# A change to a kernel

A Trainium2 kernel in Tile. Each change is traced through the code before it is run; then its result is given, and at the end why.

## The inputs

From the reference program:

~~~python
D_MODEL = 1024
BATCH = 1
SEQ = 1024
DEPTH = 1
GRID_W = 64
CTX_LEN = 256
D_FOURIER = 256
FOURIER_GROUPS = 4
D_CONV = 256
CONV_WIDTH = 31
N_NA_HEADS = 8
NA_HEAD_DIM = 64
D_NA = N_NA_HEADS * NA_HEAD_DIM
WIN_ROWS = 8
WIN_COLS = 16
QKV_START = D_FOURIER + 2 * D_CONV
KV_START = QKV_START + D_NA
D_IN = QKV_START + 3 * D_NA
D_MIX = D_FOURIER + D_CONV + D_NA
D_FF = 4 * D_MODEL
N_MOD = 6
RMS_EPS = 1e-6
LN_EPS = 1e-5
HEAD_DIM = 64
POOL_WIDTH = D_MODEL // 4
POOL_WINDOWS = (2, 4, 8, 16)
POOL_GROUPS = len(POOL_WINDOWS)
POOL_GROUP_DIM = POOL_WIDTH // POOL_GROUPS
ATTN_WIDTH = D_MODEL - POOL_WIDTH
ATTN_HEADS = ATTN_WIDTH // HEAD_DIM
DILATION_CFG = ((128, 1), (512, 4), (2048, 16))
N_DIL = len(DILATION_CFG)
HEADS_PER_DIL = ATTN_HEADS // N_DIL
ATTN_OUT_WIDTH = HEADS_PER_DIL * HEAD_DIM
IN_PROJ_WIDTH = POOL_WIDTH + 3 * ATTN_WIDTH
OUT_PROJ_WIDTH = POOL_WIDTH + ATTN_OUT_WIDTH
ROT_DIM = HEAD_DIM // 4
ROPE_THETA = 500000.0
D_FF_2 = 11 * D_MODEL // 4
def setup_inputs(seed=0):
    out = dict(first_inputs(seed))
    for name, value in second_inputs(seed + 1).items():
        if name != "x":
            out[name + "_2"] = value
    return out
def setup_inputs(seed=0):
    import zlib
    import numpy as np
    out = dict(_drawn_inputs(seed))
    spreads = {}
    factors = {'norm1_g': 2.893,
     'conv_dw_b': 8.0,
     'conv_norm_g': 4.961,
     'conv_norm_b': 23.723,
     'conv_pw_b': 8.0,
     'na_rpb': 8.0,
     'b_pool_2': 5.262,
     'conv_b_2': 8.0}
    for name, (base, spread) in spreads.items():
        noise = np.random.default_rng([zlib.crc32(name.encode()), seed]).standard_normal(out[name].shape)
        drawn = base * np.exp(spread * noise) if base else spread * noise
        out[name] = __import__('jax').numpy.asarray(drawn.astype(out[name].dtype))
    for name, factor in factors.items():
        out[name] = (out[name] * factor).astype(out[name].dtype)
    return out
~~~

## The kernel

This version passes the check below. Parts that the changes do not touch are left out, as marked.

~~~python
from contextlib import ExitStack
import numpy as np
import concourse.bass as bass
import concourse.tile as tile
from concourse import mybir
F32 = mybir.dt.float32
F32R = mybir.dt.float32r
I32 = mybir.dt.int32
AF = mybir.ActivationFunctionType
ALU = mybir.AluOpType
AX = mybir.AxisListType
PSUM = bass.MemoryType.PSUM
DRAM = bass.MemoryType.DRAM
P = 128
S = 1024
D = 1024
KT = 8
H = 512
NCTX = 256
# ... lines 20 to 37 left out
def _tw(w):
    k, m = w.shape
    return np.ascontiguousarray(
        w.reshape(k // P, P, m // P, P).transpose(2, 1, 0, 3).reshape(m // P, P, k)
    )
def _nw(w, cols):
    k, m = w.shape
    a = w.reshape(k // 256, 2, P, m // cols, cols).transpose(3, 0, 2, 1, 4)
    return np.ascontiguousarray(a.reshape(m // cols, k // 256, P, 2 * cols))
def _kw(w, kc, mc):
    k, m = w.shape
    a = w.reshape(k // (kc * P), kc, P, m // mc, mc).transpose(0, 3, 2, 1, 4)
    return np.ascontiguousarray(a.reshape(k // (kc * P), m // mc, P, kc * mc))
def shape_constants():
    n = np.arange(512, dtype=np.float64)
# ... lines 53 to 55 left out
    dft = dft.reshape(2, 2, 4, P, 512).transpose(0, 2, 3, 1, 4).reshape(2, 4, P, 1024)
    m = np.arange(64, dtype=np.float64)
    a64 = 2.0 * np.pi * np.mod(np.outer(m, m), 64) / 64.0
    blk = np.zeros((2, P, P))
    for g in range(2):
        blk[0, 64 * g:64 * g + 64, 64 * g:64 * g + 64] = np.cos(a64)
        blk[1, 64 * g:64 * g + 64, 64 * g:64 * g + 64] = np.sin(a64)
    rowm = np.full((8, 16, 2, 12), 1.0e30)
    colm = np.full((8, 16, 3, 32), 1.0e30)
    for rh in range(2):
        for b in range(8):
            r = 8 * rh + b
            r0 = min(max(r - 4, 0), 8) - 4 * rh
            rowm[b, :, rh, r0:r0 + 8] = 0.0
    for ct, (qc, kc) in enumerate([(0, 0), (16, 8), (48, 32)]):
        for i in range(16):
            c = qc + i
            c0 = min(max(c - 8, 0), 48) - kc
            colm[:, i, ct, c0:c0 + 16] = 0.0
# ... lines 75 to 92 stand in the diff
    }
def prepare(i):
    a = {k: np.asarray(v) for k, v in i.items()}
    out = dict(shape_constants())
    out["xT"] = np.ascontiguousarray(a["x"][0].T.reshape(KT, P, 2, H).transpose(2, 1, 0, 3).reshape(2, P, KT * H))
    out["pos"] = np.ascontiguousarray(a["positions_2"][0].reshape(KT, P).T)
    out["ctxT"] = np.ascontiguousarray(
        a["ctx"][0].T.reshape(KT, P, NCTX).transpose(1, 0, 2).reshape(P, KT * NCTX))
    vec = []
    for n, w in VECS:
        v = a[n]
        if n == "conv_dw_w":
            v = np.ascontiguousarray(v[0].reshape(31, 2, P).transpose(2, 1, 0)).reshape(P, 62)
        elif n == "conv_w_2":
            v = np.ascontiguousarray(v[0].reshape(3, 22, P).transpose(2, 0, 1)).reshape(P, 66)
        else:
            v = _cols(v)
        vec.append(v)
    out["vec"] = np.ascontiguousarray(np.concatenate(vec, axis=1))
    out["ada"] = _nw(a["ada_w"][0], 512)
    out["ada2"] = _nw(a["w_ada_2"][0], 512)
    out["w_in_t"] = _tw(np.ascontiguousarray(a["w_in"][0][:, :1792]))
    out["w_in_v"] = _nw(np.ascontiguousarray(a["w_in"][0][:, 1792:]), 512)
    out["w_fourier"] = np.ascontiguousarray(a["w_fourier"][0].reshape(2, P, 256))
    out["conv_pw"] = _tw(a["conv_pw_w"][0])
    r = np.zeros((8, RPB_HEAD), a["na_rpb"].dtype)
    rv = np.zeros((8, 15, 32), a["na_rpb"].dtype)
    rv[:, :, :31] = a["na_rpb"][0]
    r[:, RPB_PAD:RPB_PAD + 480] = rv.reshape(8, 480)
# ... lines 122 to 127 left out
    qkv = np.ascontiguousarray(w[:, 256:]).reshape(D, 3, 3, 256).transpose(0, 2, 1, 3).reshape(D, 9 * 256)
    out["w_qkv2"] = _kw(np.ascontiguousarray(qkv), 4, 256)
    wp = np.zeros((2, P, P), a["w_pool_2"].dtype)
# ... lines 131 to 138 left out
def body(tc, A, stop=99, dbg=None):
    with ExitStack() as es:
        _body(tc, tc.nc, A, es, stop, dbg or {})
def _body(tc, nc, A, es, stop, dbg):
    def pool(name, bufs=1, space=None, side=None, st=None):
        kw = {}
        if space is not None:
            kw["space"] = space
        if side is not None:
            kw["side"] = side
        if space is not DRAM:
            kw["reuse_waits"] = "tile"
        return (st or es).enter_context(tc.tile_pool(name=name, bufs=bufs, **kw))
    E = {}
    def mmt():
        return E["mm"].tile([P, H], F32, tag="mm", name="mm")
    def auxt():
        return E["aux"].tile([P, H], F32, tag=E["auxtag"], name="aux")
    def banks(st, n_mm, n_aux):
        E["mm"] = pool("psmm", bufs=n_mm, space=PSUM, st=st)
        E["aux"] = pool("psaux", bufs=n_aux, space=PSUM, st=st) if n_aux else E["mm"]
        E["auxtag"] = "aux" if n_aux else "mm"
    dma = nc.sync.dma_start
# ... lines 162 to 164 left out
    pl = nc.gpsimd
    mm = nc.tensor.matmul
    def f(t):
        return t.bitcast(F32)
    def flat(t):
        n = len(t.shape) - 1
        names = " ".join("abcde"[:n])
        return t.rearrange(f"p {names} -> p ({names})") if n > 1 else t
    dram = pool("dram", space=DRAM)
    const = pool("const")
    acts = pool("acts")
    tmp = pool("tmp", bufs=2)
# ... lines 177 to 179 left out
    def V(name):
        o, w = VOFF[name]
        return vec[:, o:o + w]
    AH = acts.tile([P, KT, S], F32R, name="AH")
    AL = acts.tile([P, KT, S], F32R, name="AL")
    def atile(k, h):
        return AH[:, k, h * H:(h + 1) * H], AL[:, k, h * H:(h + 1) * H]
    def half(h, ks=range(KT)):
        return [atile(k, h) for k in ks]
    cst = const.tile([P, NC], F32, name="cst")
    ident = cst[:, 0:P]
# ... lines 191 to 196 left out
    col_d = const.tile([P, 1], F32, name="col_d")
# ... lines 198 to 200 left out
    mod2 = const.tile([P, 48], F32, name="mod2")
# ... lines 202 to 205 left out
        pl.tensor_scalar(out=h, in0=r, scalar1=1.0, scalar2=0.0, op0=ALU.mult, op1=ALU.add)
        E["lo"].tensor_tensor(out=l, in0=r, in1=f(h), op=ALU.subtract)
    E["lo"] = pl
    class Weights:
        def __init__(self, st, bufs_raw=3, bufs=4):
            self.raw = pool("wraw", bufs=bufs_raw, st=st)
            self.sp = pool("wsp", bufs=bufs, st=st)
        def load(self, src, width=1024):
            r = self.raw.tile([P, width], F32, tag="wr", name="wr")
            dma(r, src)
            h = self.sp.tile([P, width], F32R, tag="wh", name="wh")
            l = self.sp.tile([P, width], F32R, tag="wl", name="wl")
            split(h, l, r)
            return h, l
    W = Weights(es, 2, 4)
    def mm3(ps, wh, wl, xh, xl, start, stop_):
        mm(ps, wh, xh, start=start, stop=False)
        mm(ps, wh, xl, start=False, stop=False)
        E["last"] = mm(ps, wl, xh, start=False, stop=stop_)
    def mods_acc(src, g, v, wpool, apool=None):
        accs = [(apool or stg).tile([P, H], F32, tag=z, name="macc", bufs=2) for z in ("kh", "kl")]
# ... lines 227 to 236 left out
        pl.tensor_tensor(out=accs[0], in0=accs[0], in1=accs[1], op=ALU.add)
# ... lines 238 to 245 left out
    def mods_two(g, wpool):
# ... lines 247 to 253 left out
        row = tmp.tile([P, H], F32, tag="t2", name="mrow", bufs=3)
        act(row[0:2, :], ps[0:2, :], AF.Copy)
        pt = auxt()
# ... lines 257 to 259 left out
        for v, dst in enumerate((mod, modc)):
            dve.tensor_tensor(out=dst[:, 4 * g:4 * g + 4], in0=pv_[:, v], in1=V("ada_b")[:, 4 * g:4 * g + 4],
                              op=ALU.add)
    def rstd_core(v, nb):
        q = tmp.tile([P, 2, 4], F32, tag="rq", name="rq")
        y, t = q[:, 0, :nb], q[:, 1, :nb]
        act(t, v, AF.Sqrt)
        dve.reciprocal(out=y, in_=t)
        dve.scalar_tensor_tensor(out=t, in0=v, scalar=-0.5, in1=y, op0=ALU.mult, op1=ALU.mult)
        dve.tensor_tensor(out=t, in0=t, in1=y, op=ALU.mult)
        dve.scalar_tensor_tensor(out=y, in0=t, scalar=1.5, in1=y, op0=ALU.add, op1=ALU.mult)
        return y
    def spread(y, nb, w):
        dg = tmp.tile([P, H], F32, tag="t2", name="dg", bufs=3)
        for b in range(nb):
            dve.tensor_scalar(out=dg[:, b * P:(b + 1) * P], in0=ident, scalar1=y[:, b:b + 1], scalar2=None,
                              op0=ALU.mult)
        pr = auxt()[:, :w]
        i_ = mm(pr, ones, dg[:, :w], start=True, stop=True)
        return pr, i_
    def colsum(accs, col, w, eps):
        nb = w // P
# ... lines 282 to 288 left out
    def rstd_of(accs, col, eps, w=H):
        v, nb, _ = colsum(accs, col, w, eps)
        return spread(rstd_core(v, nb), nb, w)[0]
    class SumSq:
        def __init__(self, w=H, tag="nacc", pool_=None, engs=(0,)):
            self.accs = {e: (pool_ or tmp).tile([P, H], F32, tag=f"{tag}{e}", name=tag)[:, :w] for e in engs}
            self.seen = set()
            self.n = 0
            self.w = w
            self.engs = engs
        def add(self, x, scale=None):
            kw = {} if scale is None else {"scale": scale}
            e = self.engs[self.n % len(self.engs)]
            acc = self.accs[e]
            if e not in self.seen:
                act(acc, x, AF.Square, **kw)
                self.seen.add(e)
            else:
                sq = tmp.tile([P, H], F32, tag="t2", name="nsq", bufs=3)[:, :self.w]
                act(sq, x, AF.Square, **kw)
                (dve, pl)[e].tensor_tensor(out=acc, in0=acc, in1=sq, op=ALU.add)
            self.n += 1
        def all(self):
            return list(self.accs.values())
    def modnorm(x, r, a, sh, hi, lo, w=H):
        u = tmp.tile([P, H], F32, tag="t2", name="nu", bufs=3)[:, :w]
        dve.scalar_tensor_tensor(out=u, in0=x, scalar=a, in1=r, op0=ALU.mult, op1=ALU.mult)
        act(hi, u, AF.Identity, bias=sh)
        dve.scalar_tensor_tensor(out=lo, in0=u, scalar=sh, in1=f(hi), op0=ALU.add, op1=ALU.subtract)
    def scales(dst, m_, o, g):
        for k in range(KT):
            dve.scalar_tensor_tensor(out=dst[:, k:k + 1], in0=m_[:, o + k:o + k + 1], scalar=1.0,
                                     in1=g[:, k:k + 1], op0=ALU.add, op1=ALU.mult)
    def dbg_act(name, ks=range(KT), fix=None):
        if name in dbg:
            for h in range(2):
                for k in ks:
                    hi, lo = atile(k, h)
                    t = tmp.tile([P, H], F32, name="dt", tag="t2", bufs=3)
                    if fix and fix(k):
                        a_, b_ = fix(k)
# ... lines 330 to 345 left out
    XS = dram.tile([KT, P, S], F32, name="XS")
    a1 = const.tile([P, 2, KT], F32, name="a1")
    def proj_t(wh, wl, xt, nk=KT, n=H):
        p_ = mmt()[:, :n]
# ... lines 350 to 355 left out
    with ExitStack() as sa:
# ... lines 357 to 369 left out
        with ExitStack() as sx:
# ... lines 371 to 373 left out
            def norm1(h):
# ... lines 375 to 378 left out
                ss = SumSq(engs=(0, 1))
# ... lines 380 to 388 left out
            for q in range(2):
                for g in (2 + q, q):
                    mods_two(g, aw)
                ks = range(4 * q, 4 * q + 4)
# ... lines 393 to 418 left out
        def q_proj(pr, ps=None):
            wq = W.load(A["w_in_t"][6 + pr])
            for h in range(2):
                p_ = ps.tile([P, H], F32, tag="fill", name="fill") if ps else mmt()
# ... lines 423 to 439 left out
            u0 = tmp.tile([P, H], F32, tag="t2", name="u0", bufs=3)
# ... lines 441 to 443 left out
                us = tmp.tile([P, H], F32, tag="t2", name="us", bufs=3)
# ... lines 445 to 453 left out
        with ExitStack() as sx:
            cx = pool("cxp", side="right", st=sx).tile([P, KT, NCTX], F32, name="cx")
            dma(flat(cx), A["ctxT"])
            ss = SumSq(NCTX, engs=(0, 1))
# ... lines 458 to 510 left out
        for ct in range(2):
# ... lines 512 to 517 left out
        def conv_tail():
# ... lines 519 to 535 left out
            for h in range(2):
                v_, nb, i_ = colsum([vp[:, ct, hs[h]] for ct in range(2)], col_c, H, 1.0e-5)
# ... lines 538 to 560 left out
        for _ in q_proj(0):
# ... lines 562 to 576 left out
        for _ in tail:
# ... lines 578 to 583 left out
        with ExitStack() as sb:
# ... lines 585 to 587 left out
            obank = psm.tile([P, H], F32, name="obank", bufs=1)
# ... lines 589 to 598 left out
            def load_head(hd):
                pr, e = divmod(hd, 2)
                rows = slice(64 * e, 64 * e + 64)
                qs = b2.tile([P, 8, P], F32R, tag="qs", name="qs")
                ks = b2.tile([P, 16, 64], F32R, tag="ks", name="ks")
# ... lines 604 to 619 left out
            live = {}
            den = {}
            def qk(n):
                hd, t = divmod(n, 8)
                rh, c = divmod(t, 4)
                qs, ks, kl, kcs, kcl, vw, vx = heads[hd]
                c0 = (0, 8, 24, 32)[c]
                r0 = 4 * rh
                s_ = psm.tile([P, 1024], F32, tag="s", name="s", bufs=3)
                cb, sl_ = s_[:, 256:512], s_[:, 512:896]
# ... lines 630 to 636 left out
                st_ = b2.tile([P, 1], F32, tag="st", name="st", bufs=4)
# ... lines 638 to 642 left out
            def tr(n):
                s_, p_, vw, vx = live[n]
                tp = s_[:, 256:896].rearrange("p (a b) -> p a b", a=5)
                pt = b2.tile([P, 5, P], F32, tag="pt", name="pt")
# ... lines 647 to 651 left out
            def pv(n):
# ... lines 653 to 655 left out
                pt, vw, vx = live.pop(n)
                o_ = obank[:, c * 64:c * 64 + 64]
# ... lines 658 to 667 left out
            def emit_o(pr, rh):
                kh, kl = hilo()
                for j in range(2):
                    tp = obank[:, 256:512]
# ... lines 672 to 683 left out
            fill = fillers()
# ... lines 685 to 759 left out
    if "mix" in dbg:
        for h in range(2):
            for k in range(KT):
                hi, lo = atile(k, h)
# ... lines 764 to 766 left out
                t2 = tmp.tile([P, H], F32, name="dt", tag="t2", bufs=3)
# ... lines 768 to 774 left out
    def group(wt_pairs, acts_, nk, n=H):
        p_ = mmt()[:, :n]
# ... lines 777 to 783 left out
    def rope_tables(rp):
        pi_ = rp.tile([P, KT], I32, name="posi")
        dma(pi_, A["pos"])
# ... lines 787 to 789 left out
        a_ = rp.tile([P, KT, 8], F32, name="ang")
        for t in range(KT):
            dve.tensor_scalar(out=a_[:, t], in0=invf, scalar1=pf[:, t:t + 1], scalar2=None, op0=ALU.mult)
        c_, parts = 2.0 * np.pi, []
        for _ in range(4):
            e_ = np.floor(np.log2(c_)) - 11
            q_ = np.floor(c_ / 2.0 ** e_) * 2.0 ** e_
            parts.append(float(q_))
# ... lines 798 to 802 left out
        for i in range(3):
            dve.tensor_scalar(out=k_, in0=a_, scalar1=float(1.0 / (2.0 * np.pi)), scalar2=None, op0=ALU.mult)
            if i < 2:
                dve.tensor_copy(out=ki, in_=k_)
                dve.tensor_copy(out=k_, in_=ki)
            else:
                dve.tensor_scalar(out=k_, in0=k_, scalar1=12582912.0, scalar2=None, op0=ALU.add)
                dve.tensor_scalar(out=k_, in0=k_, scalar1=-12582912.0, scalar2=None, op0=ALU.add)
            dve.tensor_copy(out=kr, in_=k_)
            dve.tensor_tensor(out=kl, in0=k_, in1=f(kr), op=ALU.subtract)
            for p_ in parts:
                for z in (f(kr), kl):
                    dve.scalar_tensor_tensor(out=a_, in0=z, scalar=-p_, in1=a_, op0=ALU.mult, op1=ALU.add)
        dve.tensor_scalar(out=a_, in0=a_, scalar1=3.1415925, scalar2=-3.1415925, op0=ALU.min, op1=ALU.max)
        act(sin, a_, AF.Sin)
        dve.scalar_tensor_tensor(out=k_, in0=a_, scalar=-1.0, in1=a_, op0=ALU.mult, op1=ALU.max)
# ... lines 819 to 825 stand in the diff
        for h in range(2):
            dma(flat(X[:, h]), A["xT"][h])
        with ExitStack() as sb:
            banks(sb, 6, 2)
            ct_ = pool("ctmp", st=sb)
            with ExitStack() as sr:
                rope_tables(pool("rope", side="right", st=sr))
            hh = pool("hh", bufs=9, st=sb)
            def norm2(h, ss):
                r = rstd_of(ss.all(), col_d, 1.0e-6)
                for k in range(KT):
                    modnorm(X[:, h, k], r, a2[:, 0, k:k + 1], mod[:, 24 + k:25 + k], *atile(k, h))
            sums = [SumSq(), SumSq()]
            order = (2, 3, 4, 5, 6, 7, 0, 1)
            for mp in range(4):
                ws = [W.load(A["w_out"][2 * mp + j]) for j in range(2)]
                mods(A["ada"], 6 + mp, 0, mod, V("ada_b"), W.raw)
                if mp == 3:
                    scales(a2[:, 0], mod, 32, V("norm2_g"))
                for h in range(2):
                    for j in range(2):
                        m = 2 * mp + j
                        tc_ = tcols(ws[j], KT)
                        p_ = group([tc_[k] for k in order],
                                   [[mview(k, z) for z in atile(k, h)] for k in order], KT)
                        dve.scalar_tensor_tensor(out=X[:, h, m], in0=p_, scalar=mod[:, 16 + m:17 + m],
                                                 in1=X[:, h, m], op0=ALU.mult, op1=ALU.add)
                        sums[h].add(X[:, h, m])
                    if mp == 3:
                        norm2(h, sums[h])
            if "x1" in dbg:
                for h in range(2):
                    for k in range(KT):
                        dma(dbg["x1"][k * P:(k + 1) * P, h * H:(h + 1) * H], X[:, h, k])
# ... lines 860 to 862 left out
            def up1(ms):
                ws = [W.load(A["w1"][m]) for m in ms]
                for h in range(2):
                    for m, w in zip(ms, ws):
                        p_ = group(tcols(w, KT), half(h), KT)
                        r = tmp.tile([P, H], F32, tag="t2", name="r", bufs=3)
                        act(r, p_, AF.Relu)
                        s = ct_.tile([P, H], F32, tag="hs", name="hs")
                        pl.tensor_tensor(out=s, in0=r, in1=r, op=ALU.mult)
                        a_ = hh.tile([P, H], F32R, tag="hh", name="hh")
                        b_ = hh.tile([P, H], F32R, tag="hl", name="hl")
                        act(a_, r, AF.Square)
                        dve.tensor_tensor(out=b_, in0=s, in1=f(a_), op=ALU.subtract)
                        hid[m, h] = (a_, b_)
            def down1(c, last):
                ws = []
                for mp in range(4):
                    ws.append(W.load(A["w2"][c, mp]))
                    if not last:
                        for h in range(2):
                            down_m(c, mp, ws[mp], h)
                if last:
                    for h in range(2):
                        for mp in range(4):
                            down_m(c, mp, ws[mp], h)
                        finish1(h)
            def down_m(c, mp, w, h):
                for j in range(2):
                    m = 2 * mp + j
                    p_ = group([(w[0][:, k * 256 + j * P:k * 256 + (j + 1) * P],
                                 w[1][:, k * 256 + j * P:k * 256 + (j + 1) * P]) for k in range(4)],
                               [hid[4 * c + k, h] for k in range(4)], 4)
                    dve.scalar_tensor_tensor(out=X[:, h, m], in0=p_, scalar=mod[:, 40 + m:41 + m],
                                             in1=X[:, h, m], op0=ALU.mult, op1=ALU.add)
                    if c == 7:
                        fsum[h][0].add(X[:, h, m])
                        fsum[h][1].add(X[:, h, m], scale=V("final_norm_g")[:, m:m + 1])
            fsum = [[SumSq(), SumSq(tag=f"nacc2{h}", pool_=ct_, engs=(1,))] for h in range(2)]
# ... lines 901 to 918 stand in the diff
            for g in (10, 11):
                mods(A["ada"], g, 0, mod, V("ada_b"), W.raw)
            for c in range(8):
                if c < 7:
                    up1((4 * c + 4,))
                if c < 6:
                    mods(A["ada2"], 2 * c, 2, mod2, V("b_ada_2"), W.raw)
                if c == 2:
                    scales(a2[:, 1], mod2, 8, V("g_pre_mix_2"))
                    dve.tensor_tensor(out=a2[:, 1], in0=a2[:, 1], in1=V("final_norm_g"), op=ALU.mult)
                down1(c, c == 7)
                if c < 7:
                    up1((4 * c + 5,))
                    if c < 6:
                        mods(A["ada2"], 2 * c + 1, 2, mod2, V("b_ada_2"), W.raw)
                    up1((4 * c + 6, 4 * c + 7))
    dbg_act("h2")
# ... lines 936 to 947 stand in the diff
            if g == 1:
                b, r = divmod(t, 4)
                return slice(512 * b + r, 512 * b + r + 4 * 127 + 1, 4)
            return slice(t, t + 8 * 127 + 1, 8)
        def keys(g, t):
            if g == 0 and t > 0:
                return slice((t - 1) * P, (t + 1) * P), 2
# ... lines 955 to 988 stand in the diff
                    xh, xl = AH[:, k, sl], AL[:, k, sl]
                    wh, wl = (z[:, (k % 4) * 256:(k % 4 + 1) * 256] for z in wq[w_][k // 4])
                    mm(p_, xh, wh, start=(k == 0), stop=False)
                    mm(p_, xh, wl, start=False, stop=False)
                    mm(p_, xl, wh, start=False, stop=(k == KT - 1))
                if len(pend) > 1 or (pend and w_ == 2):
                    trans()
                if w_ == 2:
# ... lines 997 to 1085 stand in the diff
                dve.tensor_tensor(out=s_[:, g:g + 1], in0=q[:, 1 + g:2 + g], in1=d_[g], op=ALU.mult)
# ... lines 1087 to 1105 stand in the diff
            for j in range(2):
                nc.tensor.transpose(tp[:, j * P:(j + 1) * P], flat(acc)[:, j * P:(j + 1) * P], ident)
            src = tp[:, 0:256].rearrange("p (a b) -> p a b", a=2)
# ... lines 1109 to 1129 stand in the diff
            full, top = slice(0, P), slice(64, P)
            B, C = bc[:, 0], bc[:, 1]
            for ct in range(2):
                dbl(B, u[:, ct], 1, full)
                if ct == 0:
                    dbl(C, B, 2, top)
                else:
                    dbl(C, B, 2, full)
# ... lines 1138 to 1218 stand in the diff
    with ExitStack() as sf:
        banks(sf, 6, 2)
        yp = pool("yp", st=sf)
        Y = yp.tile([P, 2, KT, H], F32, name="Y3")
        gp = pool("gp", bufs=2, st=sf)
        hp = pool("hp", bufs=6, st=sf)
        cw = V("conv_w_2")
        cb = V("conv_b_2")
        hid = {}
        def up2(js):
            ws = [(W.load(A["w_up"][j]), W.load(A["w_up"][22 + j])) for j in js]
            Gs = []
            for j in js:
                G = gp.tile([P, 2 + S], F32, tag="G", name="G")
                pl.memset(G[:, 0:2], 0.0)
                Gs.append(G)
            for h in range(2):
                for j, (wg, wv), G in zip(js, ws, Gs):
                    p_ = group(tcols(wg, KT), half(h), KT)
                    act(G[:, 2 + h * H:2 + (h + 1) * H], p_, AF.Copy)
                    C = gp.tile([P, H], F32, tag="C", name="C", bufs=2)
                    act(C, p_, AF.Identity, scale=cw[:, 44 + j:45 + j], bias=cb[:, j:j + 1])
# ... lines 1241 to 1247 left out
                    a_ = hp.tile([P, H], F32R, tag="hh", name="hh")
                    b_ = hp.tile([P, H], F32R, tag="hl", name="hl")
                    act(a_, C, AF.Copy)
                    dve.tensor_tensor(out=b_, in0=C, in1=f(a_), op=ALU.subtract)
                    hid[j, h] = (a_, b_)
        def down_m(c, w, m, h):
            o_ = (m % 4) * P
# ... lines 1255 to 1276 left out
        def down2(c):
            ws = [W.load(A["w_down"][c, q]) for q in range(2)]
# ... lines 1279 to 1298 left out
def kernel(**inputs):
# ... lines 1300 to 1302 left out
    arrays, A = {}, {}
    for name, a in prepare(inputs).items():
        arrays[f"in_{name}_dram"] = a
        A[name] = nc.dram_tensor(f"in_{name}_dram", a.shape, mybir.dt.from_np(a.dtype), kind="ExternalInput").ap()
    A["out"] = nc.dram_tensor("out_0_dram", OUT, F32, kind="ExternalOutput").ap()
# ... lines 1308 to 1311 left out
~~~

## The check

Each version is built for the chip and then run in the instruction-level simulator with its race detector on. The run must end, and the outputs must be finite and agree with the reference within bounds. A version can fail by a data race, a semaphore race, a deadlock, NaN or inf, wrong values, a read of memory that it has not written, or a refusal by the build. The simulator fills memory that was never written with NaN and refuses most reads of bytes that still belong to an earlier tile. Tile gives a tile its slot at its first write; tiles of one tag take their slots in the order in which the code first writes them, while other ready work may be reordered; a deadlock over slots is found when the kernel is built. The race detector takes semaphore waits and drains, with what follows from them, as order. Queue order serves between TensorE's matmuls and transposes, except in the row-tile case below; on another engine it does not order a compute instruction's write after an earlier compute instruction's read, whatever the distance. It also counts as data races, when nothing orders them, two engines on one PSUM bank and 32-partition quadrant, reads included; two matmuls from different row tiles of one tiling mode into one bank and quadrant; and two Pool instructions in which different Q7 cores both read or both write the same 16 partitions, the cores being counted from each operand's start partition. A wait on an engine's compute instruction covers its earlier compute instructions. Most reads of SBUF or PSUM bytes last written under another tensor's name are refused, padding included.

## Change 1, to the kernel above

~~~diff
--- before.py
+++ after.py
@@ -75,18 +75,18 @@
     i = np.arange(P)[:, None]
     j = np.arange(2 * P)[None, :]
     dist = P + i - j
-    m2a = np.where((dist >= 0) & (dist <= P), 0.0, -1.0e30)
+    m2a = np.where((dist >= 0) & (dist <= P), 0.0, 1.0e30)
     d2 = i - j[:, :P]
-    m2b = np.where((d2 >= 0) & (d2 % 2 == 0), 0.0, -1.0e30)
-    t = np.arange(S, dtype=np.float64)
-    rc = np.zeros((2, P, S))
+    m2b = np.where((d2 >= 0) & (d2 % 2 == 0), 0.0, 1.0e30)
+    t = np.arange(16, dtype=np.float64)
+    rc = np.zeros((2, P, 16))
     for g, w in enumerate((2, 4, 8, 16)):
         rc[g // 2, 64 * (g % 2):64 * (g % 2) + 64] = 1.0 / np.minimum(t + 1.0, float(w))
     invf = np.float32(500000.0) ** (-np.arange(0, 16, 2, dtype=np.float32) / np.float32(16))
     cst = np.concatenate([np.eye(P), blk[0], blk[1], m2a, m2b, np.tile(invf, (P, 1))], axis=1)
     return {
         "dft": np.ascontiguousarray(dft, dtype=np.float32),
-        "rcnt": np.ascontiguousarray(rc.transpose(1, 0, 2).reshape(P, 2 * S), dtype=np.float32),
+        "rcnt": np.ascontiguousarray(rc.transpose(1, 0, 2).reshape(P, 32), dtype=np.float32),
         "cst": np.ascontiguousarray(cst, dtype=np.float32),
         "rowm": np.ascontiguousarray(rowm.reshape(P, 24)[::-1], dtype=np.float32),
         "colm": np.ascontiguousarray(colm.reshape(P, 96)[::-1], dtype=np.float32),
@@ -819,7 +819,6 @@
         dve.tensor_scalar(out=k_, in0=k_, scalar1=-1.0, scalar2=float(np.pi / 2), op0=ALU.mult, op1=ALU.add)
         act(cos, k_, AF.Sin)
     a2 = const.tile([P, 2, KT], F32, name="a2")
-    R1 = const.tile([P, 2, 4], F32, name="R1")
     with ExitStack() as sx:
         xp = pool("xp", st=sx)
         X = xp.tile([P, 2, KT, H], F32, name="X")
@@ -901,18 +900,21 @@
             def finish1(h):
                 v1, nb, _ = colsum(fsum[h][0].all(), col_d, H, 1.0e-6)
                 v2, _, _ = colsum(fsum[h][1].all(), col_d, H, 0.0)
-                y1 = rstd_core(v1, nb)
+                y1 = tmp.tile([P, 4], F32, tag="ry", name="ry")
+                dve.tensor_copy(out=y1, in_=rstd_core(v1, nb))
                 t = tmp.tile([P, 4], F32, tag="rt", name="rt")
-                dve.tensor_copy(out=R1[:, h], in_=y1)
                 dve.tensor_tensor(out=t, in0=v2, in1=y1, op=ALU.mult)
                 dve.tensor_tensor(out=t, in0=t, in1=y1, op=ALU.mult)
                 dve.tensor_scalar(out=t, in0=t, scalar1=1.0e-6, scalar2=None, op0=ALU.add)
                 y2 = rstd_core(t, nb)
-                dve.tensor_tensor(out=t, in0=y2, in1=R1[:, h], op=ALU.mult)
+                dve.tensor_tensor(out=t, in0=y2, in1=y1, op=ALU.mult)
                 r = spread(t, nb, H)[0]
                 for k in range(KT):
                     modnorm(X[:, h, k], r, a2[:, 1, k:k + 1], mod2[:, k:k + 1], *atile(k, h))
+                r = spread(y1, nb, H)[0]
                 for k in range(KT):
+                    dve.scalar_tensor_tensor(out=X[:, h, k], in0=X[:, h, k], scalar=V("final_norm_g")[:, k:k + 1],
+                                             in1=r, op0=ALU.mult, op1=ALU.mult)
                     dma(XS[k, :, h * H:(h + 1) * H], X[:, h, k])
             up1((0, 1))
             up1((2, 3))
@@ -936,12 +938,20 @@
     if stop <= 6:
         return
     OG = dram.tile([2, S, 264], F32, name="OG")
+    a3 = const.tile([P, 3, KT], F32, name="a3")
     with ExitStack() as sd:
-        banks(sd, 3, 0)
-        psd = pool("psd", bufs=2, space=PSUM, st=sd)
-        qkv = pool("qkv", bufs=2, st=sd)
+        qkv = pool("qkv", st=sd)
         d2 = pool("d2", bufs=2, st=sd)
+        ps_ = sd.enter_context(ExitStack())
+        banks(ps_, 3, 0)
+        psd = pool("psd", bufs=3, space=PSUM, st=ps_)
         T = {}
+        buf = {1: 0, 2: 1, 0: 0}
+        for j in range(2):
+            for nm in "qk":
+                T[nm, j] = None
+        def big(nm, shape, name):
+            return qkv.tile(shape, F32, tag=nm, name=name)
         def tok(g, t):
             if g == 0:
                 return slice(t * P, (t + 1) * P)
@@ -955,34 +965,28 @@
             if g == 1 and t > 3:
                 return slice(t - 4, t - 4 + 4 * 255 + 1, 4), 2
             return tok(g, t), 1
-        def proj2(g, first=False):
+        pend = []
+        def trans():
+            g, w_, t, nat = pend.pop(0)
+            dst = T[g, "qkv"[w_]]
+            tp = mmt()
+            for j in range(2):
+                nc.tensor.transpose(tp[:, j * P:(j + 1) * P], flat(nat)[:, j * P:(j + 1) * P], ident)
+            src = tp[:, 0:256].rearrange("p (a b) -> p a b", a=2)
+            if t % 2:
+                act(dst[:, :, t * P:(t + 1) * P], src, AF.Copy)
+            else:
+                dve.tensor_copy(out=dst[:, :, t * P:(t + 1) * P], in_=src)
+        def proj2(g, seq):
             wq = {}
-            def load(w_):
-                wq[w_] = [W.load(A["w_qkv2"][kc, 3 * g + w_]) for kc in range(2)]
-                nm = "qkv"[w_]
-                T[g, nm] = qkv.tile([P, 2, S] if w_ < 2 else [P, KT, 256], F32, tag=nm + "T", name=nm + "T")
-            load(0)
-            if first:
-                load(1)
-            seq = [(w_, t) for w_ in range(3) for t in range(KT)]
-            if first:
-                seq = [(w_, t) for hh_ in range(2) for w_ in range(2) for t in range(4 * hh_, 4 * hh_ + 4)]
-                seq += [(2, t) for t in range(KT)]
-            pend = []
-            def trans():
-                w_, t, nat = pend.pop(0)
-                dst = T[g, "qkv"[w_]]
-                tp = mmt()
-                for j in range(2):
-                    nc.tensor.transpose(tp[:, j * P:(j + 1) * P], flat(nat)[:, j * P:(j + 1) * P], ident)
-                src = tp[:, 0:256].rearrange("p (a b) -> p a b", a=2)
-                if t % 2:
-                    act(dst[:, :, t * P:(t + 1) * P], src, AF.Copy)
-                else:
-                    dve.tensor_copy(out=dst[:, :, t * P:(t + 1) * P], in_=src)
-            for w_, t in seq:
+            for n_, (w_, t) in enumerate(seq):
                 if w_ not in wq:
-                    load(w_)
+                    wq[w_] = [W.load(A["w_qkv2"][kc, 3 * g + w_]) for kc in range(2)]
+                    if len(wq) > 2:
+                        wq.pop(next(iter(wq)))
+                    nm = "qkv"[w_]
+                    if (g, nm) not in T:
+                        T[g, nm] = big(nm + str(buf[g]), [P, 2, S] if w_ < 2 else [P, KT, 256], nm + "T")
                 p_ = mmt()[:, :256]
                 for k in range(KT):
                     sl = tok(g, t) if w_ == 2 else slice(t * P, (t + 1) * P)
@@ -997,89 +1001,92 @@
                     act(T[g, "v"][:, t], p_, AF.Copy)
                 else:
                     nat = d2.tile([P, 4, 64], F32, tag="nat", name="nat", bufs=4)
-                    act(flat(nat), p_, AF.Copy, scale=0.125 if w_ == 0 else 1.0)
+                    act(flat(nat), p_, AF.Copy, scale=-0.125 if w_ == 0 else 1.0)
                     rt = d2.tile([P, 4, 4, 8], F32, tag="rt", name="rt")
                     cb = cos[:, t:t + 1, :].to_broadcast([P, 4, 8])
                     sb_ = sin[:, t:t + 1, :].to_broadcast([P, 4, 8])
                     t1, t2 = nat[:, :, 0:8], nat[:, :, 8:16]
-                    e_ = pl
-                    e_.tensor_tensor(out=rt[:, 0], in0=t1, in1=cb, op=ALU.mult)
-                    e_.tensor_tensor(out=rt[:, 1], in0=t2, in1=sb_, op=ALU.mult)
-                    e_.tensor_tensor(out=rt[:, 2], in0=t2, in1=cb, op=ALU.mult)
-                    e_.tensor_tensor(out=rt[:, 3], in0=t1, in1=sb_, op=ALU.mult)
-                    e_.tensor_tensor(out=t1, in0=rt[:, 0], in1=rt[:, 1], op=ALU.subtract)
-                    e_.tensor_tensor(out=t2, in0=rt[:, 2], in1=rt[:, 3], op=ALU.add)
-                    pend.append((w_, t, nat))
+                    pl.tensor_tensor(out=rt[:, 0], in0=t1, in1=cb, op=ALU.mult)
+                    pl.tensor_tensor(out=rt[:, 1], in0=t2, in1=sb_, op=ALU.mult)
+                    pl.tensor_tensor(out=rt[:, 2], in0=t2, in1=cb, op=ALU.mult)
+                    pl.tensor_tensor(out=rt[:, 3], in0=t1, in1=sb_, op=ALU.mult)
+                    pl.tensor_tensor(out=t1, in0=rt[:, 0], in1=rt[:, 1], op=ALU.subtract)
+                    pl.tensor_tensor(out=t2, in0=rt[:, 2], in1=rt[:, 3], op=ALU.add)
+                    pend.append((g, w_, t, nat))
+                if n_ == len(seq) - 1:
+                    while pend:
+                        trans()
                 yield
-            while pend:
-                trans()
         live = {}
         outs = {}
+        accs = {}
         def qk2(n):
             g, t, j = n
             if j == 0:
                 outs[g, t] = d2.tile([P, 4, 66], F32, tag="ot", name="ot", bufs=4)
+                if g == 0:
+                    og = []
+                    for i in (1, 2):
+                        o_ = d2.tile([P, 4, 66], F32, tag=f"og{i}", name="og")
+                        dma(flat(o_), OG[i - 1, t * P:(t + 1) * P, :])
+                        og.append(o_)
+                    outs["m", t] = og
             ot = outs[g, t]
             rows = slice(64 * (j % 2), 64 * (j % 2) + 64)
             ksl, nk = keys(g, t)
             w = nk * P
-            s_ = psd.tile([P, 256], F32, tag="s", name="s")[:, :w]
-            mm(s_, T[g, "q"][rows, j // 2, tok(g, t)], T[g, "k"][rows, j // 2, ksl], start=True, stop=True)
+            s_ = psd.tile([P, 2, 256], F32, tag="s", name="s")
+            mm(s_[:, 0, :w], T[g, "q"][rows, j // 2, tok(g, t)], T[g, "k"][rows, j // 2, ksl], start=True, stop=True)
             mask = cst[:, 640:768] if g == 2 else cst[:, 640 - w:640]
-            ss_ = d2.tile([P, 256], F32, tag="ss", name="ss")[:, :w]
-            dve.tensor_tensor_reduce(out=ss_, in0=s_, in1=mask, scale=1.0, scalar=-3.0e38,
-                                     op0=ALU.add, op1=ALU.max, accum_out=ot[:, j, 65:66])
-            nm_ = d2.tile([P, 1], F32, tag="nm", name="nm", bufs=4)
-            dve.tensor_scalar(out=nm_, in0=ot[:, j, 65:66], scalar1=-1.0, scalar2=None, op0=ALU.mult)
-            p_ = d2.tile([P, 256], F32, tag="p", name="p")[:, :w]
-            act(p_, ss_, AF.Exp, bias=nm_, accum_out=ot[:, j, 64:65])
-            live[n] = (p_, nk)
+            p_ = d2.tile([P, 256], F32, tag="p", name="p", bufs=3)[:, :w]
+            dve.tensor_tensor_reduce(out=p_, in0=s_[:, 0, :w], in1=mask, scale=1.0, scalar=3.0e38,
+                                     op0=ALU.add, op1=ALU.min, accum_out=ot[:, j, 65:66])
+            act(p_, p_, AF.Exp, bias=ot[:, j, 65:66], scale=-1.0, accum_out=ot[:, j, 64:65])
+            live[n] = (s_, p_, nk)
         def tr2(n):
             g, t, j = n
-            p_, nk = live[n]
-            tp = psd.tile([P, 2, P], F32, tag="t", name="t")
+            s_, p_, nk = live[n]
+            w = nk * P
             pt = d2.tile([P, 2, P], F32, tag="pt", name="pt")
             for i in range(nk):
-                nc.tensor.transpose(tp[:, i], p_[:, i * P:(i + 1) * P], ident)
+                nc.tensor.transpose(s_[:, 1, i * P:(i + 1) * P], p_[:, i * P:(i + 1) * P], ident)
             if j % 2:
-                act(pt[:, :nk], tp[:, :nk], AF.Copy)
+                act(flat(pt)[:, :w], s_[:, 1, :w], AF.Copy)
             else:
-                dve.tensor_copy(out=pt[:, :nk], in_=tp[:, :nk])
+                dve.tensor_copy(out=flat(pt)[:, :w], in_=s_[:, 1, :w])
             live[n] = (pt, nk)
-        obank = psd.tile([P, 2, 4, 64], F32, name="obank", bufs=1)
+        obs = {}
         def pv2(n):
             g, t, j = n
             pt, nk = live.pop(n)
-            o_ = obank[:, t % 2]
+            if j == 0:
+                obs[g, t] = psd.tile([P, 4, 64], F32, tag="o", name="o", bufs=2)
+            o_ = obs[g, t]
             for i in range(nk):
                 vt = t if i == nk - 1 else (t - 1 if g == 0 else t - 4)
                 mm(o_[:, j], pt[:, i], T[g, "v"][:, vt, 64 * j:64 * j + 64], start=(i == 0), stop=(i == nk - 1))
             if j == 3:
-                ot = outs[g, t]
+                obs.pop((g, t))
+                ot = outs.pop((g, t))
                 act(ot[:, :, 0:64], o_, AF.Copy)
                 if g > 0:
-                    outs.pop((g, t))
                     sl = tok(g, t)
                     st_ = sl.step or 1
                     dma(bass.AP(tensor=OG.tensor, offset=OG.offset + ((g - 1) * S + sl.start) * 264,
                                 ap=[[st_ * 264, P], [1, 264]]), ot.rearrange("p a b -> p (a b)"))
                 else:
-                    merge(t)
-        def merge(t):
-            o0 = outs.pop((0, t))
-            og = [o0]
-            for g in (1, 2):
-                o_ = d2.tile([P, 4, 66], F32, tag=f"og{g}", name="og")
-                dma(flat(o_), OG[g - 1, t * P:(t + 1) * P, :])
-                og.append(o_)
+                    merge(t, ot)
+        def merge(t, ot):
+            og = [ot] + outs.pop(("m", t))
+            e_ = dve if t % 4 == 3 else pl
             q = d2.tile([P, 6, 4], F32, tag="mg", name="mg")
             M = q[:, 0:1]
             m_ = [o_[:, :, 65:66].rearrange("p a b -> p b a") for o_ in og]
             d_ = [o_[:, :, 64:65].rearrange("p a b -> p b a") for o_ in og]
-            dve.tensor_tensor(out=M, in0=m_[0], in1=m_[1], op=ALU.max)
-            dve.tensor_tensor(out=M, in0=M, in1=m_[2], op=ALU.max)
+            dve.tensor_tensor(out=M, in0=m_[0], in1=m_[1], op=ALU.min)
+            dve.tensor_tensor(out=M, in0=M, in1=m_[2], op=ALU.min)
             for g in range(3):
-                dve.tensor_tensor(out=q[:, 1 + g:2 + g], in0=m_[g], in1=M, op=ALU.subtract)
+                dve.tensor_tensor(out=q[:, 1 + g:2 + g], in0=M, in1=m_[g], op=ALU.subtract)
             act(flat(q[:, 1:4]), flat(q[:, 1:4]), AF.Exp)
             s_ = d2.tile([P, 3, 4], F32, tag="mg2", name="mg2")
             for g in range(3):
@@ -1087,19 +1094,15 @@
             dve.tensor_tensor(out=q[:, 4:5], in0=s_[:, 0:1], in1=s_[:, 1:2], op=ALU.add)
             dve.tensor_tensor(out=q[:, 4:5], in0=q[:, 4:5], in1=s_[:, 2:3], op=ALU.add)
             dve.reciprocal(out=q[:, 5:6], in_=q[:, 4:5])
+            acc = d2.tile([P, 4, 64], F32, tag="macc2", name="macc2", bufs=3)
             for g in range(3):
                 dve.tensor_tensor(out=q[:, 1 + g:2 + g], in0=q[:, 1 + g:2 + g], in1=q[:, 5:6], op=ALU.mult)
-            acc = d2.tile([P, 4, 64], F32, tag="macc2", name="macc2")
-            for j in range(4):
-                for g in range(3):
-                    w_ = q[:, 1 + g, j:j + 1]
-                    if g == 0:
-                        dve.tensor_scalar(out=acc[:, j], in0=og[g][:, j, 0:64], scalar1=w_, scalar2=None, op0=ALU.mult)
-                    else:
-                        dve.scalar_tensor_tensor(out=acc[:, j], in0=og[g][:, j, 0:64], scalar=w_, in1=acc[:, j],
-                                                 op0=ALU.mult, op1=ALU.add)
+                wb = q[:, 1 + g].to_broadcast([P, 4, 64])
+                z = acc if g == 0 else og[g][:, :, 0:64]
+                e_.tensor_tensor(out=z, in0=og[g][:, :, 0:64], in1=wb, op=ALU.mult)
+                if g:
+                    e_.tensor_tensor(out=acc, in0=acc, in1=z, op=ALU.add)
             accs[t] = acc
-        accs = {}
         def merge_out(t):
             acc = accs.pop(t)
             tp = mmt()
@@ -1109,21 +1112,20 @@
             act(AH[:, 2:4, t * P:(t + 1) * P], src, AF.Copy)
             dve.tensor_tensor(out=AL[:, 2:4, t * P:(t + 1) * P], in0=src, in1=f(AH[:, 2:4, t * P:(t + 1) * P]),
                               op=ALU.subtract)
-        def pool_branch():
-            u = qkv.tile([P, 2, S], F32, tag="qT", name="up")
+        PB = {}
+        def pool_u():
+            u = PB["u"] = big("q1", [P, 2, S], "up")
             for ct in range(2):
                 w = W.load(A["w_u2"][ct])
                 for h in range(2):
                     p_ = group(tcols(w, KT), half(h), KT)
                     act(u[:, ct, h * H:(h + 1) * H], p_, AF.Copy)
                     yield
-            bc = qkv.tile([P, 2, S], F32, tag="kT", name="bc")
-            rc = qkv.tile([P, 2, S], F32, tag="vT", name="rc")
+        def pool_mix():
+            u = PB["u"]
+            bc = PB["bc"] = big("k1", [P, 2, 2, S // 2], "bc").rearrange("p a b c -> p a (b c)")
+            rc = d2.tile([P, 2, 16], F32, tag="rc", name="rc", bufs=1)
             dma(flat(rc), A["rcnt"])
-            wp = d2.tile([P, 256], F32, tag="wp", name="wp", bufs=1)
-            dma(wp, A["w_pool"])
-            bs = d2.tile([P, 2], F32, tag="bs", name="bs", bufs=1)
-            dve.tensor_tensor(out=bs, in0=V("b_pool_2"), in1=V("pool_scale_2"), op=ALU.mult)
             def dbl(dst, src, w, rows):
                 pl.tensor_tensor(out=dst[rows, w:S], in0=src[rows, w:S], in1=src[rows, 0:S - w], op=ALU.add)
                 act(dst[rows, 0:w], src[rows, 0:w], AF.Copy)
@@ -1138,81 +1140,121 @@
                     dbl(B, C, 4, full)
                     dbl(C, B, 8, top)
                 for z, rows in ((B, slice(0, 64)), (C, top)):
-                    dve.tensor_tensor(out=B[rows], in0=z[rows], in1=rc[rows, ct], op=ALU.mult)
-                dve.tensor_tensor(out=B, in0=B, in1=u[:, ct], op=ALU.subtract)
-                for h in range(2):
+                    dve.tensor_tensor(out=B[rows, 0:16], in0=z[rows, 0:16], in1=rc[rows, ct], op=ALU.mult)
+                    dve.scalar_tensor_tensor(out=u[rows, ct, 16:S], in0=z[rows, 16:S], scalar=rc[rows, ct, 15:16],
+                                             in1=u[rows, ct, 16:S], op0=ALU.mult, op1=ALU.subtract)
+                dve.tensor_tensor(out=u[:, ct, 0:16], in0=B[:, 0:16], in1=u[:, ct, 0:16], op=ALU.subtract)
+        def pool_out():
+            u = PB["u"]
+            wp = d2.tile([P, 256], F32, tag="wp", name="wp", bufs=1)
+            dma(wp, A["w_pool"])
+            bs = d2.tile([P, 2], F32, tag="bs", name="bs", bufs=1)
+            dve.tensor_tensor(out=bs, in0=V("b_pool_2"), in1=V("pool_scale_2"), op=ALU.mult)
+            for h in range(2):
+                for ct in range(2):
                     p_ = mmt()
-                    mm(p_, wp[:, ct * P:(ct + 1) * P], B[:, h * H:(h + 1) * H], start=True, stop=True)
+                    mm(p_, wp[:, ct * P:(ct + 1) * P], u[:, ct, h * H:(h + 1) * H], start=True, stop=True)
                     y = tmp.tile([P, H], F32, tag="t2", name="yp", bufs=3)
                     act(y, p_, AF.Identity, scale=V("pool_scale_2")[:, ct:ct + 1], bias=bs[:, ct:ct + 1])
                     hi, lo = atile(ct, h)
                     split(hi, lo, y)
                     yield
-        for _ in proj2(2, True):
-            pass
-        for g in (2, 1, 0):
-            fill = proj2(g - 1) if g > 0 else pool_branch()
-            seq = [(g, t, j) for t in range(KT) for j in range(4)]
-            for i in range(len(seq) + 2):
-                if i < len(seq):
-                    qk2(seq[i])
-                if i % 4 != 3 and (g > 0 or i % 3 == 0):
-                    next(fill, None)
-                if 0 <= i - 1 < len(seq):
-                    tr2(seq[i - 1])
-                if i >= 2:
-                    pv2(seq[i - 2])
-            for _ in fill:
-                pass
-        for t in range(KT):
-            merge_out(t)
-    for nm, ks in (("pool", (0, 1)), ("attn2", (2, 3))):
-        if nm in dbg:
-            for h in range(2):
-                for i, k in enumerate(ks):
-                    hi, lo = atile(k, h)
-                    t = tmp.tile([P, H], F32, name="dt", tag="t2", bufs=3)
-                    dve.tensor_tensor(out=t, in0=f(hi), in1=f(lo), op=ALU.add)
-                    dma(dbg[nm][i * P:(i + 1) * P, h * H:(h + 1) * H], t)
-    if stop <= 7:
-        return
-    a3 = const.tile([P, 3, KT], F32, name="a3")
-    with ExitStack() as sy:
-        banks(sy, 6, 2)
-        xp = pool("xp2", st=sy)
-        X = xp.tile([P, 2, KT, H], F32, name="X2")
-        Y = xp.tile([P, 2, KT, H], F32, name="Y2")
-        scales(a3[:, 0], mod2, 32, V("g_pre_ffn_2"))
-        dve.tensor_tensor(out=a3[:, 1], in0=mod2[:, 16:24], in1=V("g_post_mix_2"), op=ALU.mult)
-        dve.tensor_tensor(out=a3[:, 2], in0=mod2[:, 40:48], in1=V("g_post_ffn_2"), op=ALU.mult)
-        for h in range(2):
-            for k in range(KT):
-                dma(X[:, h, k], XS[k, :, h * H:(h + 1) * H])
-            r = spread(R1[:, h], 4, H)[0]
-            for k in range(KT):
-                dve.scalar_tensor_tensor(out=X[:, h, k], in0=X[:, h, k], scalar=V("final_norm_g")[:, k:k + 1], in1=r,
-                                         op0=ALU.mult, op1=ALU.mult)
-        ws = [W.load(A["w_out2"][0, mp]) for mp in range(4)]
-        for h in range(2):
-            ss = SumSq(tag="dacc", pool_=xp, engs=(0, 1))
+        Y = {}
+        ssq = {}
+        def w_out2(h):
+            if h == 0:
+                PB["w"] = [W.load(A["w_out2"][0, mp]) for mp in range(4)]
+            ws = PB["w"]
+            tags = (("v1", "q1"), ("q0", "k0"))[h]
+            Y[h] = [big(tg, [P, 4, H], "Y2") for tg in tags]
+            ss = ssq[h] = SumSq(engs=(0, 1))
             for m in range(KT):
                 w = ws[m // 2]
                 o_ = (m % 2) * P
                 p_ = group([(w[0][:, k * 256 + o_:k * 256 + o_ + P], w[1][:, k * 256 + o_:k * 256 + o_ + P])
                             for k in range(4)], half(h, range(4)), 4)
-                act(Y[:, h, m], p_, AF.Copy)
-                ss.add(Y[:, h, m])
-            r = rstd_of(ss.all(), col_d, 1.0e-6)
-            s2 = SumSq(tag="dacc", pool_=xp, engs=(0, 1))
+                y = Y[h][m // 4][:, m % 4]
+                act(y, p_, AF.Copy)
+                ss.add(y)
+                yield
+        def run(it):
+            for _ in it:
+                pass
+        def chain(*its):
+            for it in its:
+                yield from it
+        lo4, hi4 = range(4), range(4, 8)
+        h0 = [(w_, t) for w_ in range(3) for t in lo4]
+        h1 = [(w_, t) for w_ in (2, 1, 0) for t in hi4]
+        run(proj2(1, h0))
+        def merges(ts):
+            for t in ts:
+                merge_out(t)
+            yield
+        def mix_now():
+            pool_mix()
+            yield
+        seq = [(g, t, j) for g in (1, 2, 0) for t in range(KT) for j in range(4)]
+        full = [(w_, t) for w_ in range(3) for t in range(KT)]
+        plan = [
+            (0, 16, 12, proj2(1, h1)),
+            (16, 32, 24, proj2(2, full)),
+            (32, 64, 12, proj2(0, h0)),
+            (64, 80, 17, chain(pool_u(), mix_now(), proj2(0, h1))),
+            (82, 99, 13, chain(pool_out(), merges(lo4), w_out2(0))),
+        ]
+        for i in range(len(seq) + 2):
+            if i < len(seq):
+                qk2(seq[i])
+            if 0 <= i - 1 < len(seq):
+                tr2(seq[i - 1])
+            for a_, b_, n_, it in plan:
+                if a_ <= i < b_:
+                    for _ in range((i - a_ + 1) * n_ // (b_ - a_) - (i - a_) * n_ // (b_ - a_)):
+                        next(it, None)
+                    if i == b_ - 1:
+                        run(it)
+            if i >= 2:
+                pv2(seq[i - 2])
+        run(plan[-1][3])
+        for t in hi4:
+            merge_out(t)
+        for nm, ks in (("pool", (0, 1)), ("attn2", (2, 3))):
+            if nm in dbg:
+                for h in range(2):
+                    for i, k in enumerate(ks):
+                        hi, lo = atile(k, h)
+                        t = tmp.tile([P, H], F32, name="dt", tag="t2", bufs=3)
+                        dve.tensor_tensor(out=t, in0=f(hi), in1=f(lo), op=ALU.add)
+                        dma(dbg[nm][i * P:(i + 1) * P, h * H:(h + 1) * H], t)
+        if stop <= 7:
+            return
+        ps_.close()
+        banks(sd, 6, 2)
+        scales(a3[:, 0], mod2, 32, V("g_pre_ffn_2"))
+        dve.tensor_tensor(out=a3[:, 1], in0=mod2[:, 16:24], in1=V("g_post_mix_2"), op=ALU.mult)
+        dve.tensor_tensor(out=a3[:, 2], in0=mod2[:, 40:48], in1=V("g_post_ffn_2"), op=ALU.mult)
+        xst = big("k1", [P, 4, H], "xst")
+        def post(h):
+            for k in range(4):
+                dma(xst[:, k], XS[k, :, h * H:(h + 1) * H])
+            r = rstd_of(ssq[h].all(), col_d, 1.0e-6)
+            s2 = SumSq(engs=(0, 1))
+            ys = [Y[h][k // 4][:, k % 4] for k in range(KT)]
             for k in range(KT):
-                dve.scalar_tensor_tensor(out=Y[:, h, k], in0=Y[:, h, k], scalar=a3[:, 1, k:k + 1], in1=r,
-                                         op0=ALU.mult, op1=ALU.mult)
-                (dve if k % 2 else pl).tensor_tensor(out=X[:, h, k], in0=X[:, h, k], in1=Y[:, h, k], op=ALU.add)
-                s2.add(X[:, h, k])
-                dma(XS[k, :, h * H:(h + 1) * H], X[:, h, k])
+                y = ys[k]
+                dve.scalar_tensor_tensor(out=y, in0=y, scalar=a3[:, 1, k:k + 1], in1=r, op0=ALU.mult, op1=ALU.mult)
+                (dve if k % 2 else pl).tensor_tensor(out=y, in0=y, in1=xst[:, k % 4], op=ALU.add)
+                if k < 4:
+                    dma(xst[:, k], XS[k + 4, :, h * H:(h + 1) * H])
+                s2.add(y)
+                dma(XS[k, :, h * H:(h + 1) * H], y)
             r = rstd_of(s2.all(), col_d, 1.0e-6)
             for k in range(KT):
-                modnorm(X[:, h, k], r, a3[:, 0, k:k + 1], mod2[:, 24 + k:25 + k], *atile(k, h))
+                modnorm(ys[k], r, a3[:, 0, k:k + 1], mod2[:, 24 + k:25 + k], *atile(k, h))
+        post(0)
+        run(w_out2(1))
+        post(1)
     dbg_act("h3")
     if stop <= 8:
         return
~~~

### Trace

1. Hunks, in order.
   - Constants: masks become +1e30; `rcnt` shrinks to [P, 32].
   - `R1` is removed; `finish1` gets tag `ry`, and X is scaled before it is stored to XS.
   - The `sd` stage: `qkv` has one buffer per tag (q0,k0,v0,q1,k1,v1); `ps_` holds 3 mm banks, `s` 3, `o` 2.
   - `proj2` takes a sequence and shares `pend`; q is scaled by -0.125.
   - `qk2` uses min and loads the OG tiles when `j == 0` for g = 0; `tr2` transposes into the second half of the `s` bank; `pv2` has its own `o` tiles.
   - `merge` works on Pool or VectorE, with `macc2` bufs=3.
   - The pool branch splits in three; `w_out2`, the `plan` and `post` replace the X2/Y2 stage.

2. Masks and signs. With q scaled by -0.125, s = -logit. `op0=ALU.add, op1=ALU.min` gives m = -max, and `scale=-1.0, bias=ot[:, j, 65:66]` gives exp(logit - max), masked entries 0. In `merge`, M = min m and `in0=M, in1=m_[g]` gives max_g - gmax. Columns: 384 + 256 = 640, then 128 more to 768, matching the slices. The signs agree.

3. `finish1`: does the copy of y1 survive the second `rstd_core`? It sits in its own tag `ry`, while `rq` rotates. `modnorm` reads the unscaled X, and the scaling follows in program order before the DMA to XS. Both spreads are written by a matmul before use. Closed.

4. PSUM: 3 + 3 + 2 = 8 banks. `s_` is 2 x 256 x 4 = 2048 bytes, one bank. The transposes into `s_[:, 1]` depend on `p_`, hence on the VectorE read of `s_[:, 0]`, so PE does not enter while that read runs. After `ps_.close()`, 6 + 2 = 8.

5. Has-written bits in `o`: for each j the pair start/accumulate ends before j+1 starts, and PE keeps program order. The Trainium skill's PSUM page says a `first_mm` matmul clears bits over the bank, not data, so finished columns stay.

6. Projection timing.
   - Group 1 h0 runs ahead; h1 ends at i=15, and tile 4 begins at i=16.
   - `proj2(2, full)` ends at i=31; group 2 begins at i=32.
   - `proj2(0, h0)`: 12(i-31)//32 first reaches 1 at i=34, after `pv2(seq[31])` at i=33, so q0/k0/v0 are rewritten after group 1's readers.
   - i=64 to 79: pool_u 4 + mix 1 + 12 = 17 items; tile 4 of group 0 begins at i=80. `pend` is emptied at each sequence's last item.

7. `macc2` has 3 slots. Merges of t=0..4 come at i=69, 73, 77, 81, 85; the `merges` item is the fifth of (82, 99, 13), at i=88 (7*13//17 = 5). So acc 3 needs acc 0's slot, released by a merge_out later in the code. Is there a cycle? merge_out(0) needs an `mm` slot after the pool_out tiles, which need `u` and `wp` only; none needs acc 3. It is ready work that may go ahead, so no cycle is visible.

8. Pool mix: `rc[rows, ct, 15:16]` is 1/w for w up to 16. Columns 16 and up become z/w - u, columns 0:16 are B - u. That matches the former formula. `u` in q1 and `bc` in k1 are first written after i=63, group 2's last `qk2`.

9. The moved OG load. In `qk2`, for g = 0 and j = 0: `dma(flat(o_), OG[i - 1, t * P:(t + 1) * P, :])`. It formerly stood in `merge`, called from `pv2`. Who writes those rows before it?
   - seq[63] = (2, 7, 3) and seq[64] = (0, 0, 0).
   - At i=64 the loop calls `qk2(seq[64])`, which reads OG[1] rows 0..127.
   - Group 2's tile 7 is stored when `pv2(seq[63])` runs, at i - 2 = 63, so i=65.
   - That store covers `slice(t, t + 8 * 127 + 1, 8)` with t=7: rows 7, 15, ..., 1023. Sixteen of them (7, 15, ..., 127) lie in the block read at i=64.

10. Could something make the read wait? Tile derives dependencies from the traced order. The read is traced before the store, so the edge is store-after-read, the wrong way round. OG is one DRAM tile, and only the `pv2` stores for g > 0 write it. OG[0] is complete (last store at i=33). OG[1] rows 7 mod 8 have no earlier writer, so the first read takes unwritten bytes. The next OG load, t=1, is at i=68, after i=65, and is complete; only token tile 0 suffers.

11. What follows: partitions 7, 15, ..., 127 of the `og2` tile hold fill, NaN in the simulator. If no read of them is refused, they enter the weights and acc of t=0, then AH/AL and the output projection. NaN would be the symptom if the read itself goes unrefused.

12. The rest, briefly.
   - `w_out2(0)` reads half 0 after merge_out 0..3, and half 1 is complete before `w_out2(1)`.
   - `nacc` tiles rotate through two slots with earlier readers done.
   - `xst[:, k]` is refilled after its add, and XS is read before it is rewritten.
   - `q[:, 1 + g].to_broadcast([P, 4, 64])` adds a trailing dimension; the Trainium skill does not say how this is taken, so nothing rests on it.

13. Weighing: step 9's read precedes its writer in the traced order on every schedule. It should be met as a read of never-written DRAM, with NaN as its visible consequence; a deadlock over `macc2` or a refusal of the broadcast is only possible.

Verdict before the run: it reads memory that it has not written, or goes out of bounds (chance of passing: 4 in 100).

### Result

The version produced NaN or inf.

~~~text
NonfiniteError: OG_10032 has 4224 nan elements, 12.5%
~~~

## Trying a fix

Step 9 found it. 4224 is 16 rows of 264 in `OG`, 12.5% of the 128 rows read by `qk2((0, 0, 0))`. The load must follow the store in `pv2((2, 7, 3))` and precede `merge`; `j == 2` does both and keeps it early.

~~~diff
--- before.py
+++ after.py
@@ -1025,11 +1025,11 @@
             if j == 0:
                 outs[g, t] = d2.tile([P, 4, 66], F32, tag="ot", name="ot", bufs=4)
-                if g == 0:
-                    og = []
-                    for i in (1, 2):
-                        o_ = d2.tile([P, 4, 66], F32, tag=f"og{i}", name="og")
-                        dma(flat(o_), OG[i - 1, t * P:(t + 1) * P, :])
-                        og.append(o_)
-                    outs["m", t] = og
+            if g == 0 and j == 2:
+                og = []
+                for i in (1, 2):
+                    o_ = d2.tile([P, 4, 66], F32, tag=f"og{i}", name="og")
+                    dma(flat(o_), OG[i - 1, t * P:(t + 1) * P, :])
+                    og.append(o_)
+                outs["m", t] = og
             ot = outs[g, t]
             rows = slice(64 * (j % 2), 64 * (j % 2) + 64)
~~~

The first load is now traced at i=66, after the last store at i=65, so it depends on every row it reads. Merge of tile 0 comes at i=69. The two slots of `og1` and `og2` suffice: tile 2 loads at i=74. No space is added. What remains is what the NaN may have hidden: values from the broadcast in `merge`, or a race in the later `post` stage. Neither shows in the code, so passing is likely. Chance of passing: 82 in 100.

The patched version passed the check.

The pass confirms that moving the loads behind group 2's last store cures the fault, and that the slots of `og1` and `og2` suffice; the patched version was not run on a chip. It gives up two trips of lead on every tile, though only tile 0 needed that, and keeps three trips before `merge`. Nothing that the forecast feared behind the NaN showed. The change's other hunks were not tested one by one.

## Why change 1 failed

The deciding rule comes from how Tile takes dependencies: from the traced order. In code unrolled by Python loops, as here, a load must be emitted after the store that it reads, since Tile can only hold a later store behind an earlier load. Before the change the loads stood in `merge`, which `pv2` calls at `j == 3` of group 0, after all stores of group 2. A chip is harmed too: it would load whatever those DRAM rows held before and merge it into token tile 0 (not run).

The trace in hindsight. The cause was right. Steps 9 and 10 decided it, and they hold. Step 13 says that the load "should be met as a read of never-written DRAM"; the run met it so: the NaN it reported are in `OG`, the DRAM that the load reads, so the read itself was refused, and the case of an unrefused read that step 11 had left open did not arise. The counts of steps 6 and 7 hold too: merges at i = 69 to 85, the `merges` item at i = 88, the first `proj2(0, h0)` item at i = 34.

The patched version keeps the `macc2` rotation with 3 slots and the `to_broadcast` operand, so its pass settles the doubts of steps 7 and 12 for build and simulator. How that broadcast is taken had been left open in the trace.

To carry over. When a load from a DRAM scratch tile is moved earlier in a software-pipelined loop, compare its trip number with that of the last store into those rows, counting the lag of the stage that stores. Where the two fall in one trip, the order of the calls within the trip decides: `qk2` stands before `pv2`, so a load at `j == 1`, i=65, would still be traced before the store.
